# A change to a kernel

A Trainium2 kernel in Tile for eight cores. Each change is traced through the code before it is run; then its result is given, and at the end why.

## The inputs

From the reference program:

~~~python
D_MODEL = 1024
BATCH = 1
SEQ = 256
DEPTH = 1
N_META = 16
S5_GROUP = 16
S5_GROUPS = 32
S5_WIDTH = S5_GROUP * S5_GROUPS
S5_STATE = 64
DT_MIN = 0.001
DT_MAX = 0.1
HG_HEADS = 4
HG_HEAD_DIM = 128
HG_WIDTH = HG_HEADS * HG_HEAD_DIM
CHUNK = 64
N_BRANCH = 2
IN_WIDTH = S5_WIDTH + 4 * HG_WIDTH + N_BRANCH * D_MODEL
IN_SPLITS = (S5_WIDTH, S5_WIDTH + HG_WIDTH, S5_WIDTH + 2 * HG_WIDTH,
             S5_WIDTH + 3 * HG_WIDTH, S5_WIDTH + 4 * HG_WIDTH)
N_EXPERTS = 32
TOP_K = 4
D_EXPERT = D_MODEL
SWIGLU_ALPHA = 1.702
SWIGLU_LIMIT = 7.0
MOE_BLOCK = 256
EPS = 1e-6
kernel_name = "hybrid_s5_hgrn2_moe_meta"
~~~

The reference program's inputs, by name, type and shape, before any split over the cores:

~~~text
x: bfloat16 [1, 256, 1024]
meta_tokens: bfloat16 [16, 1024]
norm1_gain: bfloat16 [1, 1024]
w_in: bfloat16 [1, 1024, 4608]
s5_lambda_re: bfloat16 [1, 32, 64]
s5_lambda_im: bfloat16 [1, 32, 64]
s5_log_dt: bfloat16 [1, 32]
s5_b_re: bfloat16 [1, 32, 64, 16]
s5_b_im: bfloat16 [1, 32, 64, 16]
s5_c_re: bfloat16 [1, 32, 16, 64]
s5_c_im: bfloat16 [1, 32, 16, 64]
s5_d: bfloat16 [1, 32, 16]
s5_w_glu: bfloat16 [1, 512, 512]
hgrn_lb_logits: bfloat16 [2, 512]
hgrn_norm_gain: bfloat16 [1, 512]
w_branch_s5: bfloat16 [1, 512, 1024]
w_branch_hgrn: bfloat16 [1, 512, 1024]
w_out: bfloat16 [1, 1024, 1024]
norm2_gain: bfloat16 [1, 1024]
w_router: bfloat16 [1, 1024, 32]
b_router: bfloat16 [1, 32]
w_gate_up: bfloat16 [1, 32, 1024, 2048]
b_gate_up: bfloat16 [1, 32, 2048]
w_down: bfloat16 [1, 32, 1024, 1024]
b_down: bfloat16 [1, 32, 1024]
final_norm_gain: bfloat16 [1024]
~~~

## The kernel

This version passes the check below. Parts that the changes do not touch are left out, as marked.

~~~python
import contextlib
import math
import numpy as np
import concourse.bass as bass
from concourse.libnrt import PhysicalAddress, get_dma_mask_from_physical, logical_to_physical_core_id
from concourse import mybir
ALL = ("core_a", "core_b", "hbm")
F32 = mybir.dt.float32
BF16 = mybir.dt.bfloat16
I32 = mybir.dt.int32
U8 = mybir.dt.uint8
AF = mybir.ActivationFunctionType
OP = mybir.AluOpType
AX = mybir.AxisListType
CAP = 64
REST = 256 - CAP
RING1 = 11
RING2 = 4
T = 272
MAGIC = 12582912.0
TWO_PI = 6.2831845
SEGS = ((64, 0), (32, 512), (32, 768))
NSEG = len(SEGS)
GATHER = dict(repeat="R (q s) f -> S (R q) s f", sizes={"s": 8})
def input_shard_spec():
    return {
        "w_gate_up": (None, ALL, None, None),
        "w_down": (None, ALL, None, None),
# ... lines 29 to 45 left out
def _tables():
# ... lines 47 to 52 left out
    for k, v in f.items():
        off[k] = (o, o + v.shape[1])
        o += v.shape[1]
        cols.append(v.astype(np.float32))
    f32 = np.concatenate(cols, 1)
    return f32, off
def kernel(tc, ins, outs):
    nc = tc.nc
    out = outs[0]
    f32np, foff = _tables()
    t_f32 = nc.inline_tensor(f32np, name="tab_f32")
    V, S, G, PE, SP = nc.vector, nc.scalar, nc.gpsimd, nc.tensor, nc.sync
    def act(out, in_, func, **kw):
        return S.activation(out, in_, func, **kw)
    def tt(out, a, b, op, eng=None):
        return (eng or V).tensor_tensor(out=out, in0=a, in1=b, op=op)
    def ts(out, a, s1, s2, op0, op1=None, eng=None):
        if op1 is None:
            return (eng or V).tensor_scalar(out=out, in0=a, scalar1=s1, scalar2=None, op0=op0)
        return (eng or V).tensor_scalar(out=out, in0=a, scalar1=s1, scalar2=s2, op0=op0, op1=op1)
    def stt(out, a, s, b, op0, op1, **kw):
        return V.scalar_tensor_tensor(out=out, in0=a, scalar=s, in1=b, op0=op0, op1=op1, **kw)
    es = contextlib.ExitStack()
    with es:
        cp = es.enter_context(tc.sbuf_pool(name="const", bufs=1))
        wp = es.enter_context(tc.sbuf_pool(name="wts", bufs=RING1))
        pp = es.enter_context(tc.psum_pool(name="ps", bufs=8))
        def ct(shape, dt, name):
            return cp.tile(shape, dt, name=name)
        def ps(shape, name, dt=F32):
            return pp.tile(shape, dt, name=name, tag="ps")
        y1all = ct([64, 8, 256], BF16, "y1all")
        p2all = ct([128, 8, 256], BF16, "p2all")
        mall = ct([128, 8, 256], BF16, "mall")
        h1all = ct([128, 8, 256], BF16, "h1all")
        lgall = ct([128, 8, 66], F32, "lgall")
        rsall = [ct([128, 8, 2 * w], BF16, f"rsall{q}") for q, (w, _) in enumerate(SEGS)]
        h2all = [ct([128, 8 + 2 * (q == NSEG - 1), w + 2], F32, f"h2all{q}") for q, (w, _) in enumerate(SEGS)]
        vn = ct([128, 2, 192], BF16, "vn")
        hx = ct([128, 528], F32, "hx")
        exch = [vn, hx, y1all, p2all, mall, h1all, *rsall, *h2all, lgall]
        es.enter_context(tc.manual_schedule())
        cc = es.enter_context(
            tc.collective(
                replica_groups=[list(range(8))], shared_outs=[t[:] for t in exch], sems=7 + 2 * NSEG
            )
        )
        S.preload_act_table_set("exp_and_others")
        tcol = ct([128, T], F32, "tcol")
        G.iota(tcol[:], pattern=[[1, T]], base=0, channel_multiplier=0, allow_small_or_imprecise_dtypes=True)
        pcol = ct([128, 1], F32, "pcol")
        G.iota(pcol[:], pattern=[[0, 1]], base=0, channel_multiplier=1, allow_small_or_imprecise_dtypes=True)
        xr = ct([128, 2, 1024], BF16, "xr")
        xin = ins["x"][0].rearrange("(t p) c -> t p c", p=128)
        SP.dma_start(out=xr[:, 0], in_=xin[0])
        cf = ct([128, f32np.shape[1]], F32, "cf")
        SP.dma_start(out=xr[:, 1], in_=xin[1])
        wo = ct([128, 8, 128], BF16, "wo")
        SP.dma_start(out=wo[:], in_=ins["w_out"][0].rearrange("(p s) c -> p s c", s=8))
        gq = ct([20, 128], BF16, "gq")
        S.dma_start(out=gq[16:18], in_=ins["s5_lambda_re"][0].rearrange("(j g) p -> j (g p)", j=2))
        S.dma_start(out=gq[18:20], in_=ins["s5_lambda_im"][0].rearrange("(j g) p -> j (g p)", j=2))
        xm = ct([16, 1024], BF16, "xm")
        S.dma_start(out=xm[:], in_=ins["meta_tokens"][:, :])
        S.dma_start(out=gq[0:8], in_=ins["norm1_gain"][0].rearrange("(k p) -> k p", p=128))
        S.dma_start(out=gq[8:16], in_=ins["norm2_gain"][0].rearrange("(k p) -> k p", p=128))
        ldq = ct([2, 2], BF16, "ldq")
        G.dma_start(out=ldq[:], in_=ins["s5_log_dt"][0].rearrange("(j g) -> j g", j=2))
        wglu = ct([64, 8, 64], BF16, "wglu")
        G.dma_start(out=wglu[:], in_=ins["s5_w_glu"][0].rearrange("(p s) c -> p s c", s=8))
        G.dma_start(out=cf[:], in_=t_f32[:, :])
        pid = SP.partition_id()
        pidv = V.partition_id()
        own = pid * 64
        def swap(dst, src, sem):
            for arm in tc.SwitchCoreId([mybir.EngineType.Pool], n=128):
                peer = PhysicalAddress.from_phys(logical_to_physical_core_id(arm.logical ^ 1))
                cc.remote_dma(
                    dst, src, remote_sem=cc.sems[sem], pid=peer.pnc, routing_id=peer.rid,
                    dma_engine_mask=get_dma_mask_from_physical(arm.pa.phys, peer.phys),
                )
            cc.wait_inc(cc.sems[sem], 16, acquire=[dst])
        def C(name):
            a, b = foff[name]
            return cf[:, a:b]
        esA = contextlib.ExitStack()
        sp = esA.enter_context(tc.sbuf_pool(name="work", bufs=1))
        def wt(shape, dt, name, tag=None):
            return sp.tile(shape, dt, name=name, tag=tag or name)
        wi_ = wt([128, 8 * 576], BF16, "wi", tag="wi")
        def wiv(c, n):
            return wi_[:, 8 * c : 8 * c + 8 * n].rearrange("p (k c) -> p k c", k=8)
        win = ins["w_in"][0].rearrange("(k p) c -> p k c", p=128)
        uo_w, fq_w, v_w = wiv(0, 128), wiv(128, 128), wiv(256, 64)
        g_w = [wiv(320, 128), wiv(448, 128)]
        segs = [
            (uo_w[:, :, 0:64], own),
            (uo_w[:, :, 64:128], 2048 + own),
            (fq_w[:, :, 0:64], 1024 + own),
            (fq_w[:, :, 64:128], 512 + own),
            (v_w, 1536 + own),
            (g_w[0], 2560 + pid * 128),
            (g_w[1], 3584 + pid * 128),
        ]
        br = ct([128, 2, 16], BF16, "br")
        bi = ct([128, 2, 16], BF16, "bi")
        cr_ = ct([64, 64], BF16, "cr_")
        ci_ = ct([64, 64], BF16, "ci_")
        lbq = ct([2, 64], BF16, "lbq")
        for i, (dst, src) in enumerate(segs):
            SP.dma_start(out=dst, in_=win[:, :, bass.ds(src, dst.shape[2])])
        SP.dma_start(out=lbq[:], in_=ins["hgrn_lb_logits"][:, bass.ds(own, 64)])
        SP.dma_start(out=cr_[:], in_=ins["s5_c_re"][0].rearrange("g h p -> (g h) p"))
        SP.dma_start(out=ci_[:], in_=ins["s5_c_im"][0].rearrange("g h p -> (g h) p"))
        G.dma_start(out=br[:], in_=ins["s5_b_re"][0].rearrange("(j g) p h -> (g p) j h", j=2))
        G.dma_start(out=bi[:], in_=ins["s5_b_im"][0].rearrange("(j g) p h -> (g p) j h", j=2))
        hown = ct([128, 2, 128], BF16, "hown")
        wb = ct([128, 8, 128], BF16, "wb")
        SP.dma_start(out=wb[0:64], in_=ins["w_branch_s5"][0].rearrange("(p s) c -> p s c", s=8))
        SP.dma_start(out=wb[64:128], in_=ins["w_branch_hgrn"][0].rearrange("(p s) c -> p s c", s=8))
        wr = ct([128, 32], BF16, "wr")
        g2o = ct([128, 1], BF16, "g2o")
        row = ct([1, 160], BF16, "row")
        gfbr = ct([128, 160], BF16, "gfbr")
        gfo, brt = gfbr[:, 0:128], gfbr[:, 128:160]
        bgu = ct([8, 4, 256], BF16, "bgu")
        bdn = ct([32, 128], BF16, "bdn")
        pidg = G.partition_id()
        def late_loads():
            G.dma_start(out=wr[:], in_=ins["w_router"][0])
            G.dma_start(out=row[:, 128:160], in_=ins["b_router"][0].rearrange("(o c) -> o c", o=1))
            G.dma_start(out=bgu[:], in_=ins["b_gate_up"][0].rearrange("e (j r) -> j e r", j=8))
            o = 0
            for w, c in SEGS:
                sl = bass.ds(pidg * w + c, w)
                G.dma_start(out=bdn[:, o : o + w], in_=ins["b_down"][0][:, sl])
                G.dma_start(out=row[:, o : o + w], in_=ins["final_norm_gain"][sl].rearrange("(o c) -> o c", o=1))
                o += w
        stream, slots = [], []
        def paced(dst, src):
            d = SP.dma_start(out=dst, in_=src)
            if len(stream) >= 4:
                tc.add_manual_dep(
                    d.ins,
                    stream[-4].ins.name,
                    mybir.DependencyInfo(mybir.DependencyClass.Sync, mybir.DependencyReason.DATA),
                    reason="pace",
                )
            stream.append(d)
        def load_slot(i, pool, tag):
            e, q = divmod(i, 6)
            w = pool.tile([128, 4096], BF16, name="w", tag=tag)
# ... lines 205 to 211 left out
            elif e < 3:
                v = w[:].rearrange("p (j c) -> p j c", j=4)
                for j in range(4):
                    r = 512 * (q - 4) + 128 * j
                    paced(v[:, j, :], ins["w_down"][0, e, r : r + 128, :])
            else:
                v = w[:].rearrange("p (j c) -> p j c", j=8)
                src = ins["w_down"][0, e].rearrange("(j p) c -> p j c", p=128)
                if q == 4:
                    pieces = [(a, a + 2, 0, 512) for a in range(0, 8, 2)]
                else:
                    pieces = [(0, 4, 0, 256), (4, 8, 0, 256), (0, 4, 256, 512), (4, 6, 256, 512), (6, 8, 256, 512)]
                for a, b, c, d in pieces:
                    paced(v[:, a:b, c:d], src[:, a:b, 512 * (q - 4) + c : 512 * (q - 4) + d])
            slots.append(v)
        for i in range(RING1):
# ... lines 228 to 234 left out
        V.memset(eps[:], 1e-6)
        V.memset(vn[:, 1, 128:192], 0.0)
        quarter = ct([128, 1], F32, "quarter")
        V.memset(quarter[:], 0.25)
# ... lines 239 to 250 left out
        def warm_at(tile_, n):
            w = tile_[:].rearrange("p a b -> p (a b)")
            for _ in range(n):
                PE.matmul(w, ones[:], warm, start=True, stop=True)
        def warm_pe(n):
            w_ps = ps([128, 512], "w_ps")
            for _ in range(n):
                PE.matmul(w_ps[:], ones[:], warm, start=True, stop=True)
        PE.addr_align(256, offset=0, max_nops=0)
        warm_pe(5)
        ldb = ct([2, 2, 64], BF16, "ldb")
        V.tensor_copy(out=ldb[:], in_=ldq[:].unsqueeze(2).to_broadcast([2, 2, 64]))
        gt_ps = ps([128, 22], "gt_ps", BF16)
        PE.transpose(gt_ps[:, 0:20], gq[:], identb[0:20, 0:20])
# ... lines 265 to 271 left out
        def sm(name, n=2):
            s_[name] = wt([128, n], F32, "s5_" + name)
            return s_[name][:]
        dt, x_, th, e_, tx = sm("dt"), sm("x"), sm("th"), sm("e"), sm("tx")
        tu, nn, tri, trs = sm("tu"), sm("nn"), sm("tri", 6), sm("trs", 6)
        tur = tri[:, 0:2]
# ... lines 278 to 280 left out
        S.copy(out=g12[:], in_=gt_ps[:])
        act(dt, ldt, AF.Exp)
        act(junk[0:16], xm[:], AF.Square, accum_out=ssq[0:16, 2:3])
        stt(junk2[:], xr[:, 1], 1.0, xr[:, 1], OP.mult, OP.mult, accum_out=ssq[:, 1:2])
        m_, m2, rec, lrr, lii = sm("m"), sm("m2"), sm("rec"), sm("lrr"), sm("lii")
        lam_ops = [
            lambda: tt(m_, lr, lr, OP.mult),
            lambda: tt(m2, li, li, OP.mult),
            lambda: tt(m_, m_, m2, OP.add),
            lambda: V.reciprocal(out=rec, in_=m_),
            lambda: tt(lrr, lr, rec, OP.mult),
            lambda: tt(lii, li, rec, OP.mult),
        ]
        tri_ops = [
            lambda: tt(x_, lr, dt, OP.mult),
            lambda: tt(th, li, dt, OP.mult),
            lambda: ts(tu, th, 1.0 / (2 * math.pi), None, OP.mult),
            lambda: ts(nn, tu, MAGIC, MAGIC, OP.add, OP.subtract),
            lambda: tt(tur, tu, nn, OP.subtract),
            lambda: ts(tri[:, 4:6], tur, 0.5, None, OP.mult),
            lambda: ts(nn, tur, 0.25, MAGIC, OP.add, OP.add),
            lambda: ts(nn, nn, MAGIC, None, OP.subtract),
            lambda: stt(tri[:, 2:4], tur, 0.25, nn, OP.add, OP.subtract),
        ]
        for op in tri_ops:
# ... lines 306 to 309 left out
        act(e_, x_, AF.Exp)
        act(tx, x_, AF.Tanh, scale=0.5)
        act(trs, tri, AF.Sin, scale=TWO_PI)
        xn = wt([128, 2, 1024], BF16, "xn", tag="x4")
        xnm = wt([16, 1024], BF16, "xnm", tag="x2a")
        ts(xn[:, 0], xr[:, 0], r1[:, 0:1], None, OP.mult)
        ts(xn[:, 1], xr[:, 1], r1[:, 1:2], None, OP.mult)
        for op in lam_ops:
            op()
        ts(xnm[:], xm[:], r1[0:16, 2:3], None, OP.mult)
        ph = wt([128, 4, T], F32, "ph", tag="bigA")
        pn = wt([128, 4, T], F32, "pn", tag="bigB")
        for j in range(2):
            act(ph[:, j, :], tcol[:], AF.Copy, scale=tur[:, j : j + 1])
            act(ph[:, 2 + j, :], tcol[:], AF.Identity, scale=tur[:, j : j + 1], bias=quarter[:])
        em1 = sm("em1")
        ts(em1, e_, 1.0, None, OP.add, eng=G)
# ... lines 327 to 349 left out
        def b16(a):
            return a.unsqueeze(2).to_broadcast([128, 2, 16])
        tt(tmpb[:], bi[:], b16(cim), OP.mult, eng=G)
        tt(bbr[:], br[:], b16(cre), OP.mult, eng=G)
# ... lines 354 to 359 left out
        for j in range(2):
            for c, src in enumerate((bbr, bbi)):
                tt(
                    bd[:, j, c, :].rearrange("p (g h) -> p g h", g=4),
                    src[:, j, :].unsqueeze(1).to_broadcast([128, 4, 16]),
                    bm[:, j, :].unsqueeze(2).to_broadcast([128, 4, 16]),
                    OP.mult,
                    eng=G,
                )
        dsk = ct([64, 1], BF16, "dsk")
        G.dma_start(out=dsk[:], in_=ins["s5_d"][0].rearrange("g (h o) -> (g h) o", o=1))
        hgain = ct([128, 1], BF16, "hgain")
        G.dma_start(out=hgain[64:128, :], in_=ins["hgrn_norm_gain"][0].rearrange("(c o) -> c o", o=1))
        cx = wt([64, 2, 4, 64], BF16, "cx")
        for c, src in enumerate((cr_, ci_)):
            tt(
                cx[:, c],
                src[:].unsqueeze(1).to_broadcast([64, 4, 64]),
                C("cmaskC")[0:64].unsqueeze(2).to_broadcast([64, 4, 64]),
                OP.mult,
                eng=G,
# ... lines 381 to 385 left out
        for i, (n, lo) in enumerate(((128, 16), (128, 144), (16, 0))):
            for k in range(8):
                src = xn[:, i, 128 * k : 128 * k + 128] if n == 128 else xnm[:, 128 * k : 128 * k + 128]
                PE.transpose(tps[k // 2][:, k % 2, lo : lo + n], src, identb[0:n, 0:n])
        for k in range(4):
            act(xg[:, k], tps[k // 2][:, k % 2], AF.Copy, scale=g12[:, k : k + 1])
        for k in (4, 6):
            tt(
                xg[:, k : k + 2], tps[k // 2][:],
                g12[:, k : k + 2].unsqueeze(2).to_broadcast([128, 2, T]), OP.mult,
            )
        ts(pn[:], ph[:], MAGIC, MAGIC, OP.add, OP.subtract)
        tt(ph[:], ph[:], pn[:], OP.subtract)
        def proj(w, lo, name, p=None, ks=range(8)):
            p = p if p is not None else ps([w.shape[2], T - lo], name)[:]
            for k in ks:
                PE.matmul(p, w[:, k, :], xg[:, k, lo:T], start=(k == 0), stop=(k == 7))
            return p
        uo = proj(uo_w, 0, "uo")
        uT = wt([64, T], BF16, "uT")
        S.copy(out=uT[:], in_=uo[0:64, :])
        tab = wt([128, 4, T], F32, "tab")
        act(tab[:], ph[:], AF.Sin, scale=TWO_PI)
        S.preload_act_table_set("exp_and_others")
        tabb = wt([128, 4, 256], BF16, "tabb")
# ... lines 411 to 416 left out
        V.tensor_copy(out=bt[:], in_=bt_ps[:])
        fq = proj(fq_w, 0, "fq", ks=range(2))
        bu = []
        for i in range(4):
# ... lines 421 to 424 left out
        PE.matmul(lb_ps[:], lbq[:], pm[:], start=True, stop=True)
        act(lbt[:, 1:2], lb_ps[:], AF.Tanh, scale=0.5)
        proj(fq_w, 0, "fq", fq, range(2, 8))
        W = [wt([128, 4, T], F32, "W0", tag="bigA"), wt([128, 4, T], F32, "W1", tag="bigB")]
        for j in range(2):
# ... lines 430 to 436 left out
        G.tensor_copy(out=tabb[:], in_=tab[:, :, 16:])
        thf = wt([64, T], F32, "thf")
        act(thf[:], fq[0:64], AF.Tanh, scale=0.5)
        thq = wt([64, 256], F32, "thq")
        qT = wt([64, 256], F32, "qT")
        act(thq[:], fq[64:128, 16:], AF.Tanh, scale=0.5)
        S.copy(out=qT[:], in_=fq[64:128, 16:])
        tho = wt([128, 256], F32, "tho")
        act(tho[64:128], uo[64:128, 16:], AF.Tanh, scale=0.5)
        sgo = wt([128, 256], F32, "sgo")
        ts(lbt[:, 2:3], lbt[:, 1:2], -0.25, 0.25, OP.mult, OP.add)
        ts(lbt[:, 3:4], lbt[:, 2:3], -1.0, 1.0, OP.mult, OP.add)
        ts(lbt[:, 4:5], lbt[:, 2:3], -1.0, None, OP.mult)
        fT = wt([64, T], F32, "fT")[:]
        kT = wt([64, T], F32, "kT")[:]
        ts(fT, thf[:], lbt[:, 2:3], lbt[:, 3:4], OP.mult, OP.add)
        ts(kT, thf[:], lbt[:, 4:5], lbt[:, 2:3], OP.mult, OP.add, eng=G)
        stt(sgo[64:128], tho[64:128], 1.0, uo[64:128, 16:], OP.add, OP.mult)
        stt(qT[:], thq[:], 1.0, qT[:], OP.add, OP.mult)
        zz = [wt([128, 2, T], BF16, "zz0"), wt([128, 2, T], BF16, "zz1")]
        for j in range(2):
            rb = rr[:, j : j + 1].to_broadcast([128, T])
            for c in range(2):
                V.tensor_tensor_scan(
                    out=zz[j][:, c], data0=rb, data1=W[j][:, 2 * c], initial=0.0, op0=OP.mult, op1=OP.add
                )
        v_ps = ps([128, 3, 64], "v_ps")
        for i, (n, lo) in enumerate(((128, 16), (128, 144), (16, 0))):
            for k in range(8):
                PE.matmul(
                    v_ps[0:n, i, :], xg[:, k, lo : lo + n], v_w[:, k, :],
                    start=(k == 0), stop=(k == 7),
                )
        S.copy(out=vn[:, 1, 0:128].rearrange("p (t c) -> p t c", t=2), in_=v_ps[:, 0:2])
        S.copy(out=vn[0:16, 1, 128:192], in_=v_ps[0:16, 2])
        swap(vn[:, 0], vn[:, 1], 5 + 2 * NSEG)
        g_ps = ps([128, 2, 256], "g_ps")
        for i in range(2):
            proj(g_w[i], 16, "g", g_ps[:, i, :])
        ct_ps = ps([128, 4, 64], "ct_ps", BF16)
        for c in range(2):
            for j in range(2):
                PE.transpose(
                    ct_ps[:, 2 * c + j, :],
                    cx[:, c, 2 * j : 2 * j + 2, :].rearrange("p a b -> p (a b)"),
                    identb[0:64, 0:64],
                )
        ctr = wt([128, 2, 64], BF16, "ctr")
        nct = wt([128, 4, 64], BF16, "nct")
        S.copy(out=ctr[:], in_=ct_ps[:, 0:2, :])
        S.mul(nct[:], ct_ps[:], -1.0)
        gth = wt([128, 2, 256], F32, "gth")
        act(gth[:], g_ps[:], AF.Tanh, scale=0.5)
        hgt = wt([128, 9, T], F32, "hgt", tag="wi")
        lf, bT, e1, e2, exq, exk, exb = (hgt[0:64, i, :] for i in range(7))
        ro = hgt[:, 7, :]
        S.preload_act_table_set("natural_log_exp_and_others")
        act(lf, fT, AF.Ln)
        late_loads()
        pr = [wt([128, 4, 256], BF16, "pr0"), wt([128, 4, 256], BF16, "pr1")]
        y_ps = ps([64, 256], "y_ps")
        n = 0
        for j in range(2):
            cj, sj = tabb[:, 2 + j, :], tabb[:, j, :]
            zr, zi = zz[j][:, 0, 16:], zz[j][:, 1, 16:]
            tt(pr[j][:, 0], zr, cj, OP.mult)
            tt(pr[j][:, 1], zi, sj, OP.mult)
            tt(pr[j][:, 2], zr, sj, OP.mult)
            tt(pr[j][:, 3], zi, cj, OP.mult)
            for q, w in enumerate((ctr[:, j], nct[:, j], nct[:, 2 + j], nct[:, 2 + j])):
                PE.matmul(y_ps[:], w, pr[j][:, q, :], start=(n == 0), stop=(n == 7))
                n += 1
        xo_ps = ps([128, 2, 128], "xo_ps", BF16)
        G.tensor_copy(out=hown[:], in_=xr[:, :, bass.ds(pidg * 128, 128)])
        for t in range(2):
            PE.transpose(xo_ps[:, t, :], hown[:, t, :], identb[:])
        xoT = ct([128, 256], BF16, "xoT")
        S.copy(out=xoT[:].rearrange("p (t c) -> p t c", t=2), in_=xo_ps[:])
        warm_pe(16)
        qd, kd, qi, ko = (hx[:].bitcast(BF16)[:, o : o + n] for o, n in ((0, 256), (256, 256), (512, 256), (768, T)))
        exd = hx[:, 520:528]
        yf = wt([64, 256], F32, "yf")
        yc = wt([64, 256], F32, "yc")
# ... lines 520 to 523 left out
        b3 = bT[:, 16:].rearrange("p (c l) -> p c l", l=32)
        e13 = e1[:, 0:256].rearrange("p (c l) -> p c l", l=32)
        tt(e13, b3, b3[:, :, 15:16].to_broadcast([64, 8, 32]), OP.subtract)
        ts(e1[:, 0:256], e1[:, 0:256], 80.0, -80.0, OP.min, OP.max)
        tt(
            e2[:, 16:].rearrange("p (c l) -> p c l", l=32),
            b3[:, :, 31:32].to_broadcast([64, 8, 32]), b3, OP.subtract, eng=G,
        )
        tt(e2[:, 0:16], bT[:, 15:16].to_broadcast([64, 16]), bT[:, 0:16], OP.subtract, eng=G)
        act(exb[:, 0:256], bT[:, 16:], AF.Exp)
        act(exq[:, 0:256], e1[:, 0:256], AF.Exp)
        act(exk[:, 0:256], e1[:, 0:256], AF.Exp, scale=-1.0)
        act(e2, e2, AF.Exp)
        tt(y3[:], yc[:], yc[:], OP.mult)
        ts(y3[:], y3[:], 0.044715, 1.0, OP.mult, OP.add)
        exb3 = exb[:, 0:256].rearrange("p (c l) -> p c l", l=32)
        V.tensor_copy(out=exd[0:64].unsqueeze(2), in_=exb3[:, :, 31:32])
        tt(qi[0:64], qT[:], exb[:, 0:256], OP.mult)
        tt(qd[0:64], qT[:], exq[:, 0:256], OP.mult)
        tt(kd[0:64], kT[:, 16:], exk[:, 0:256], OP.mult)
        tt(ko[0:64], kT, e2, OP.mult)
        swap(hx[64:128], hx[0:64], 6 + 2 * NSEG)
        tt(y3[:], y3[:], yc[:], OP.mult)
        act(y3[:], y3[:], AF.Exp, scale=-2.0 * math.sqrt(2.0 / math.pi))
        act(y3[:], y3[:], AF.Ln, bias=1.0)
        act(y3[:], y3[:], AF.Exp, scale=-1.0)
        p1 = wt([64, 256], BF16, "p1")
        tt(p1[:], yf[:], y3[:], OP.mult)
        cc.remote_dma_broadcast_einops(y1all[:], p1[:], remote_sem=cc.sems[0], **GATHER)
        cc.wait_inc(cc.sems[0], 16, acquire=[y1all[:]])
        wrf = ct([128, 32], F32, "wrf")
        V.tensor_copy(out=g2o[:], in_=g12[:, bass.ds(pidv + 8, 1)])
        tt(wrf[:], wr[:], g2o[:].to_broadcast([128, 32]), OP.mult)
        usb = ct([128, 128], BF16, "usb")
        ts(usb[:], tcol[:, 0:128], pcol[:], None, OP.is_gt)
        am = ct([128, 4, 32], U8, "am")
        stt(
            am[:], tcol[:, 0:128].rearrange("p (c l) -> p c l", c=4), pcol[:],
            C("cmask").unsqueeze(2).to_broadcast([128, 4, 32]), OP.is_ge, OP.mult,
        )
        bone = ct([8, 8, CAP], BF16, "bone")
        V.tensor_copy(out=bone[:], in_=identb[0:8, 0:8].unsqueeze(2).to_broadcast([8, 8, CAP]))
        vb = wt([128, 2, 4, 128], BF16, "vb", tag="x4")
        for t in range(2):
            for h in range(2):
                tt(
                    vb[:, t, :, 64 * h : 64 * h + 64],
                    vn[:, h, 64 * t : 64 * t + 64].unsqueeze(1).to_broadcast([128, 4, 64]),
                    C("cmask").unsqueeze(2).to_broadcast([128, 4, 64]),
                    OP.mult,
                    eng=G,
                )
        a_ps = ps([128, 2, 128], "a_ps")
        for t in range(2):
            sl = slice(128 * t, 128 * t + 128)
            PE.matmul(a_ps[:, t], kd[:, sl], qd[:, sl], start=True, stop=True)
        kot_ps = ps([128, 3, 128], "kot_ps", BF16)
        PE.transpose(kot_ps[:, 0, :], ko[:, 16:144], identb[:])
        PE.transpose(kot_ps[:, 1, :], ko[:, 144:272], identb[:])
        PE.transpose(kot_ps[0:16, 2, :], ko[:, 0:16], identb[:])
        kot = wt([128, 3, 128], BF16, "kot")
# ... lines 585 to 588 left out
        kvm = ps([128, 128], "kvm")
        PE.matmul(kvm[:], kot[0:16, 2, :], vn[0:16, :, 128:192], start=True, stop=True)
        kvs = []
        for t in range(2):
# ... lines 593 to 602 left out
        for t in range(2):
            for h in range(2):
                PE.matmul(
                    o_ps[64 * h : 64 * h + 64, 128 * t : 128 * t + 128],
                    vn[:, h, 64 * t : 64 * t + 64], asb[:, t, :],
                    start=(t == 0), stop=False, skip_group_check=True,
                )
        z_ps = ps([64, 256], "z_ps")
        zc = wt([64, 256], F32, "zc")
        def step(c):
            stt(st[:, c + 1], st[:, c], exd[:, c : c + 1], kvs[c // 4][:, c % 4], OP.mult, OP.add)
        def inter(c):
            S.copy(out=sb[:, c], in_=st[:, c] if c else kvm[:])
            PE.matmul(
                o_ps[:, 32 * c : 32 * c + 32], sb[:, c], qi[:, 32 * c : 32 * c + 32],
                start=False, stop=(c == 7), skip_group_check=True,
            )
        for c in range(5):
            step(c)
            warm_pe(1)
            inter(c)
        for r in range(8):
            PE.matmul(z_ps[:], wglu[:, r, :], y1all[:, r, :], start=(r == 0), stop=(r == 7))
        for c in range(5, 8):
            if c < 7:
                step(c)
            inter(c)
        osq = wt([128, 256], BF16, "osq")
        act(osq[:], o_ps[:], AF.Square)
        os_ps = ps([128, 256], "os_ps")
        PE.matmul(os_ps[:], ones[:], osq[:], start=True, stop=True)
        p2 = wt([128, 256], BF16, "p2")
        ts(zc[:], z_ps[:], -43.0, None, OP.max)
        act(zc[:], zc[:], AF.Exp, scale=-1.0)
        act(zc[:], zc[:], AF.Ln, bias=1.0)
        act(zc[:], zc[:], AF.Exp, scale=-1.0)
        act(ro[64:128, 0:256], os_ps[64:128], AF.Ln, scale=0.25 / 128, bias=eps[64:128])
        act(ro[64:128, 0:256], ro[64:128, 0:256], AF.Exp, scale=-0.5)
        tt(p2[0:64], zc[:], p1[:], OP.mult)
        hg4 = ct([128, 1], F32, "hg4")
        ts(hg4[64:128], hgain[64:128], 0.25, None, OP.mult)
        tt(sgo[64:128], sgo[64:128], o_ps[64:128], OP.mult)
        stt(p2[64:128], sgo[64:128], hg4[64:128], ro[64:128, 0:256], OP.mult, OP.mult)
        for h in (slice(0, 64), slice(64, 128)):
            cc.remote_dma_broadcast_einops(p2all[h], p2[h], remote_sem=cc.sems[1], **GATHER)
        cc.wait_inc(cc.sems[1], 32, acquire=[p2all[:]])
        warm_pe(12)
        bs_ps = ps([128, 256], "bs_ps")
        bh_ps = ps([128, 256], "bh_ps")
        for r in range(8):
            PE.matmul(bs_ps[:], wb[0:64, r, :], p2all[0:64, r, :], start=(r == 0), stop=(r == 7))
        for r in range(8):
            PE.matmul(bh_ps[:], wb[64:128, r, :], p2all[64:128, r, :], start=(r == 0), stop=(r == 7))
        mg = wt([128, 256], BF16, "mg")
        stt(gth[:, 0], gth[:, 0], 1.0, bs_ps[:], OP.add, OP.mult)
        stt(gth[:, 1], gth[:, 1], 1.0, bh_ps[:], OP.add, OP.mult)
        tt(mg[:], gth[:, 0], gth[:, 1], OP.add)
        cc.remote_dma_broadcast_einops(mall[:], mg[:], remote_sem=cc.sems[2], **GATHER)
        cc.wait_inc(cc.sems[2], 16, acquire=[mall[:]])
        esA.close()
        sp = es.enter_context(tc.sbuf_pool(name="work2", bufs=1, reuse_waits="tile"))
        wp2 = es.enter_context(tc.sbuf_pool(name="wts2", bufs=RING2, reuse_waits="tile"))
        for i in range(RING1, RING1 + RING2):
            load_slot(i, wp2, "w2")
# ... lines 667 to 670 left out
        for r in range(8):
            PE.matmul(dt_ps[:], wo[:, r, :], mall[:, r, :], start=(r == 0), stop=(r == 7))
        h1T = wt([128, 256], F32, "h1T")
        stt(h1T[:], dt_ps[:], 0.5, xoT[:], OP.mult, OP.add)
# ... lines 675 to 682 left out
        for t in range(2):
            for r in range(8):
                PE.matmul(
                    dh_ps[:, t, :], mall[:, r, 128 * t : 128 * t + 128], wo[:, r, :],
                    start=(r == 0), stop=(r == 7),
                )
        lgm = wt([128, 66], F32, "lgm")
        V.tensor_copy(out=lgm[:], in_=lg_ps[:].rearrange("p t c -> p (t c)"))
        cc.remote_dma_broadcast_einops(lgall[:], lgm[:], remote_sem=cc.sems[4], repeat="R p f -> S p R f")
        h1o = wt([128, 256], BF16, "h1o")
        stt(
            h1o[:], dh_ps[:].rearrange("p t c -> p (t c)"), 0.5,
            hown[:].rearrange("p t c -> p (t c)"), OP.mult, OP.add,
        )
        cc.remote_dma_broadcast_einops(h1all[:], h1o[:], remote_sem=cc.sems[3], repeat="R p f -> S p R f")
        cc.wait_inc(cc.sems[4], 16, acquire=[lgall[:]])
        cc.wait_inc(cc.sems[3], 16, acquire=[h1all[:]])
        bg_ps = ps([128, 3, 2, 8], "bg_ps", BF16)
        for e in range(3):
# ... lines 702 to 713 left out
        V.tensor_reduce(
            out=lgs[:].rearrange("p t c -> p (t c)"),
            in_=lgall[:].rearrange("p r x -> p x r"),
            axis=AX.X, op=OP.add,
        )
        r2 = wt([128, 2], F32, "r2")
        act(r2[:].unsqueeze(2), lgs[:, :, 32:33], AF.Ln, scale=1.0 / 1024, bias=eps[:])
        act(r2[:], r2[:], AF.Exp, scale=-0.5)
        lg = wt([128, 2, 32], F32, "lg")
        m8 = wt([128, 2, 8], F32, "m8")
# ... lines 724 to 728 left out
        mskb = wt([128, 2, 4], BF16, "mskb")
        own4 = bass.ds(pidv * 4, 4)
        for t in range(2):
            stt(lg[:, t, :], lgs[:, t, 0:32], r2[:, t : t + 1], brt, OP.mult, OP.add)
# ... lines 733 to 739 left out
        PE.matmul(rk_ps[:, 1, :], ones[:], mskb[:, 0, :], start=False, stop=True)
        ts(negm[:].unsqueeze(2), m8[:, :, 0:1], -1.0, None, OP.mult)
        for t in range(2):
            act(wts[:, t, :], lg[:, t, :], AF.Exp, bias=negm[:, t : t + 1])
# ... lines 744 to 751 left out
        for t in range(2):
            tt(
                sel0[:, t], iota.unsqueeze(1).to_broadcast([128, 4, CAP]),
                rk[:, t, :].unsqueeze(2).to_broadcast([128, 4, CAP]), OP.is_equal,
            )
            ts(sel[:, t], sel0[:, t], r2[:, t : t + 1], None, OP.mult)
        S.preload_act_table_set("exp_and_others")
        xe = wt([128, 8, 4, CAP], BF16, "xe")
        h13 = h1all[:].rearrange("p r (t c) -> p r t c", t=2)
        for k in range(8):
            x_ps = ps([128, 4 * CAP], "x_ps")
            for t in range(2):
                rhs = sel[:, t].rearrange("p e c -> p (e c)")
                PE.matmul(x_ps[:], h13[:, k, t, :], rhs, start=(t == 0), stop=(t == 1))
            dst = xe[:, k].rearrange("p e c -> p (e c)")
            if k % 2:
                act(dst, x_ps[:], AF.Copy, scale=g12[:, 8 + k : 9 + k])
            else:
                ts(dst, x_ps[:], g12[:, 8 + k : 9 + k], None, OP.mult)
        ct_ps2 = ps([128, 4], "ct_ps2")
        for t in range(2):
# ... lines 773 to 784 left out
        wtb = wt([128, 2, 32], BF16, "wtb")
        tt(wts[:], wts[:], rden[:].unsqueeze(2).to_broadcast([128, 2, 32]), OP.mult)
        V.tensor_copy(out=wtb[:], in_=wts[:])
        wlh = wt([128, 2, 4], F32, "wlh")
        ts(wlh[:], wts[:, :, own4], 0.5, None, OP.mult)
        h1s = [wt([128, 2, 2, w], BF16, f"h1s{q}") for q, (w, _) in enumerate(SEGS)]
        for q, (w, c) in enumerate(SEGS):
            b = 128 // w
            hv = h1all[:, c // 128 : (c + 8 * w) // 128].rearrange("p k (t b c) -> p k t b c", t=2, b=b)
            for t in range(2):
                V.tensor_copy(
                    out=h1s[q][:, 0, t, :].unsqueeze(1).unsqueeze(1),
                    in_=hv[:, bass.ds(pidv // b, 1), t, bass.ds(pidv % b, 1), :],
                )
        for t in range(2):
            tt(
                selw[:, t], sel0[:, t], wlh[:, t, :].unsqueeze(2).to_broadcast([128, 4, CAP]),
                OP.mult, eng=G,
            )
# ... lines 804 to 820 left out
        def bias_terms():
            bt_ps2 = ps([128, 2, 128], "bt_ps2")
            for t in range(2):
                PE.matmul(bt_ps2[:, t, :], wlT[:, t, :], bdn[:], start=True, stop=True)
            for q, (w, _) in enumerate(SEGS):
                o = (0, 64, 96)[q]
                V.tensor_copy(out=h1s[q][:, 1], in_=bt_ps2[:, :, o : o + w])
        def gate_up(e, middle):
            if e == 3:
                return gate_up_last(middle)
            g = ps([128, 8, CAP], "g")
            u = ps([128, 8, CAP], "u")
            for k in range(8):
# ... lines 834 to 836 left out
                for j in range(8):
                    for q, dst in enumerate((g, u)):
                        PE.matmul(
                            dst[:, j, :], w[:, q, 128 * j : 128 * j + 128], xe[:, k, e, :],
                            start=(k == 0 and j == 0), stop=(k == 7), skip_group_check=True,
                        )
            ga = sp.tile([128, 8, CAP], F32, name="ga")
            up = sp.tile([128, 8, CAP], F32, name="up")
            th_ = sp.tile([128, 8, CAP], F32, name="th_")
            hd_ = sp.tile([128, 8, CAP], BF16, name="hd_", bufs=2)
            tmps.append((ga, up, th_))
            for q, (dst, src) in enumerate(((ga, g), (up, u))):
                b = bgT[:, e, q, :].unsqueeze(2).to_broadcast([128, 8, CAP])
                tt(dst[:], src[:], b, OP.add)
                if q == 0:
                    ts(ga[:], ga[:], 7.0, None, OP.min)
                    act(th_[:], ga[:], AF.Tanh, scale=0.851)
            ts(up[:], up[:], 7.0, -7.0, OP.min, OP.max)
            stt(th_[:], th_[:], 1.0, ga[:], OP.add, OP.mult)
            stt(hd_[:], up[:], 1.0, th_[:], OP.add, OP.mult)
            return hd_
        def gate_up_last(middle):
            e = 3
# ... lines 860 to 881 left out
            ga = sp.tile([128, 8, CAP], F32, name="ga")
            up = sp.tile([128, 8, CAP], F32, name="up")
            th_ = sp.tile([128, 8, CAP], F32, name="th_")
            hd_ = sp.tile([128, 8, CAP], BF16, name="hd_", bufs=2)
            tmps.append((ga, up, th_))
            halves = [slice(0, 4), slice(4, 8)]
            for i, h in enumerate(halves):
                if i == 0:
                    S.copy(out=up[:, h], in_=gu[i][1][:])
                ts(ga[:, h], gu[i][0][:], 7.0, None, OP.min)
                act(th_[:, h], ga[:, h], AF.Tanh, scale=0.851)
            ts(up[:, 0:4], up[:, 0:4], 7.0, -7.0, OP.min, OP.max, eng=G)
            for i, h in enumerate(halves):
# ... lines 895 to 897 left out
                stt(hd_[:, h], up[:, h], 1.0, th_[:, h], OP.add, OP.mult)
            return hd_
        ex = wt([128, 2, 1024], BF16, "ex")
        G.memset(ex[:], 0.0)
        def overflow(fb, cpt, tmp):
            groups = [(a, min(128, REST - a)) for a in range(0, REST, 128)]
            def flat(tile_, n):
                return tile_[:].rearrange("p a b c -> p (a b c)")[:, 0:n]
            s0 = flat(selw, 2 * REST).rearrange("p (t c) -> p t c", t=2)
            sl2 = flat(sel, 2 * REST).rearrange("p (t c) -> p t c", t=2)
            cw2 = flat(sel0, 512).rearrange("p (q t c) -> p q t c", q=2, t=2)
            xe2 = p2all[:, :, 0:REST]
            hd2 = wt([128, 8, REST], BF16, "hd2")
            ga2, up2, th2 = (x[:].rearrange("p a b -> p (a b)")[:, 0:REST] for x in tmp)
            ye2 = wt([128, 2, 256], BF16, "ye2")
            wq = mall[:]
            rke = wt([128, 2, 2], F32, "rke")
            hk = wt([128, 256], BF16, "hk")
# ... lines 916 to 918 left out
            with tc.For_i(0, 4, 1) as e:
                V.tensor_copy(out=rke[:, :, 0:1], in_=rk[:, :, bass.ds(e, 1)])
                V.tensor_copy(out=rke[:, :, 1:2], in_=wlh[:, :, bass.ds(e, 1)])
                V.tensor_copy(out=bge[:].unsqueeze(1), in_=bgu[:, bass.ds(e, 1), :])
                cps = cpt[:, 0:4, :].rearrange("p (q t) c -> p q t c", q=2)
                for t in range(2):
# ... lines 925 to 931 left out
                with tc.For_i(0, 8, 1) as k:
                    xp = fb[:, 0:REST]
                    V.tensor_copy(out=hk[:].unsqueeze(1), in_=h1all[:, bass.ds(k, 1), :])
                    V.tensor_copy(out=gk[:], in_=g12[:, bass.ds(k + 8, 1)])
                    for t in range(2):
                        PE.matmul(xp, hk[:, 128 * t : 128 * t + 128], sl2[:, t], start=(t == 0), stop=(t == 1))
                    ts(xe2[:, bass.ds(k, 1), :], xp.unsqueeze(1), gk[:], None, OP.mult)
                with tc.For_i(0, 8, 1) as j:
                    V.tensor_copy(out=bj[:].unsqueeze(1), in_=bone[:, bass.ds(j, 1), 0:1].to_broadcast([8, 1, REST]))
                    G.dma_start(
                        out=wq,
                        in_=ins["w_gate_up"][0, bass.ds(e, 1), :, bass.ds(j * 256, 256)].rearrange(
                            "o (k p) c -> p (o k) c", p=128
                        ),
# ... lines 946 to 981 left out
        class Down:
            def __init__(self, e, hd_):
                self.e, self.hd, self.tmp = e, hd_, tmps[-1]
            def mm(self):
                yT = self.yT = ps([128, 8, CAP], "yT")
                for j in range(8):
                    w = slots[6 * self.e + 4 + j // 4][:, j % 4, :]
                    for m in range(8):
                        PE.matmul(
                            yT[:, m, :], w[:, 128 * m : 128 * m + 128], self.hd[:, j, :],
                            start=(j == 0 and m == 0), stop=(j == 7), skip_group_check=True,
                        )
                self.ys = sp.tile([128, 8, CAP], BF16, name="ys")
                V.tensor_copy(out=self.ys[:, 0:4], in_=yT[:, 0:4])
                S.copy(out=self.ys[:, 4:8], in_=yT[:, 4:8])
            def tr(self):
                lo = CAP * (self.e % 2)
                ty = self.ty = ps([128, 8, 128], "ty", BF16)
                for m in range(8):
                    PE.transpose(ty[lo : lo + CAP, m, :], self.ys[:, m, :], identb[:])
                yv = yes[self.e // 2][lo : lo + CAP].rearrange("p (m c) -> p m c", m=8)
                V.tensor_copy(out=yv[:, 0:4], in_=ty[lo : lo + CAP, 0:4])
                S.copy(out=yv[:, 4:8], in_=ty[lo : lo + CAP, 4:8])
        def acc(q, t):
            return accs[(q, t)][:]
        def combine(pair, ye, q, first, last):
            w, c = SEGS[q]
            for t in range(2):
                if first:
                    accs[(q, t)] = ps([128, 8 * w], "acc")
                PE.matmul(
                    acc(q, t), cw[:, pair, t, :], ye[:, c : c + 8 * w],
                    start=first, stop=last, skip_group_check=True,
                )
# ... lines 1016 to 1029 left out
            def weights(q, js):
                for j in js:
                    for m in range(ms[q]):
                        PE.matmul(
                            yT[q][:, m, :], slots[22 + q][:, j, 128 * m : 128 * m + 128], hd_[:, j, :],
                            start=(j == 0 and m == 0), stop=(j == 7), skip_group_check=True,
                        )
            def turn(q):
                for m in range(ms[q]):
                    PE.transpose(ty[q][CAP:128, m, :], ys[q][:, m, :], identb[:])
                o = 512 * q
                yv = ye[CAP:128, o : o + 128 * ms[q]].rearrange("p (m c) -> p m c", m=ms[q])
                S.copy(out=yv, in_=ty[q][CAP:128, 0 : ms[q]])
            def tokens(js):
                for j in js:
                    PE.matmul(
                        yc[CAP:128, :], hd_[:, j, :], slots[23][:, j, 256:512], start=(j == 0), stop=(j == 7)
                    )
# ... lines 1048 to 1062 left out
        def send_part(q):
            w, _ = SEGS[q]
            part = wt([128, 8, 2, w], BF16, f"part{q}", tag=("ga", "th_", "up")[q])
            for t in range(2):
                src = acc(q, t).rearrange("p (s c) -> p s c", s=8)
                (V.tensor_copy if t == (q < 2) else S.copy)(out=part[:, :, t, :], in_=src)
            cc.remote_dma_broadcast_einops(
                rsall[q][:], part[:].rearrange("p s t c -> p s (t c)"),
                remote_sem=cc.sems[5 + q], rearrange="R p S f -> S p R f",
            )
        D = [Down(0, gate_up(0, {}))]
# ... lines 1074 to 1089 left out
        def red(q, t):
            return r_ps[q][:, t, :] if q == 1 else r_ps[q][t][:]
        def partials(q):
            w = SEGS[q][0]
            cc.wait_inc(cc.sems[5 + q], 16, acquire=[rsall[q][:]])
            terms = [h1s[q][:, i].rearrange("p t c -> p (t c)") for i in range(2)]
            terms += [rsall[q][:, c, :] for c in range(8)]
# ... lines 1097 to 1128 left out
        for q, (w, _) in enumerate(SEGS):
            cc.wait_inc(cc.sems[5 + NSEG + q], 16, acquire=[h2all[q][:, 0:8]])
            w2 = SEGS[2][0]
            dst = h2all[2][:, 8 + q, w2 : w2 + 2] if q < 2 else ss3[:]
# ... lines 1133 to 1151 left out
~~~

## The check

Each version is built for the chip and then run in the instruction-level simulator with its race detector on. The run must end, and the outputs must be finite and agree with the reference within bounds. A version can fail by a data race, a semaphore race, a deadlock, NaN or inf, wrong values, a read of memory that it has not written, or a refusal by the build. The simulator fills memory that was never written with NaN and refuses most reads of bytes that still belong to an earlier tile. Tile gives a tile its slot at its first write; tiles of one tag take their slots in the order in which the code first writes them, while other ready work may be reordered; a deadlock over slots is found when the kernel is built.

## Change 1, to the kernel above

~~~diff
--- before.py
+++ after.py
@@ -90,13 +90,19 @@
         h2all = [ct([128, 8 + 2 * (q == NSEG - 1), w + 2], F32, f"h2all{q}") for q, (w, _) in enumerate(SEGS)]
         vn = ct([128, 2, 192], BF16, "vn")
         hx = ct([128, 528], F32, "hx")
-        exch = [vn, hx, y1all, p2all, mall, h1all, *rsall, *h2all, lgall]
+        gsw = ct([128, 2, 256], BF16, "gsw")
+        gpeer = ct([128, 256], BF16, "gpeer")
+        exch = [vn, hx, gsw, gpeer, y1all, p2all, mall, h1all, *rsall, *h2all, lgall]
         es.enter_context(tc.manual_schedule())
         cc = es.enter_context(
             tc.collective(
-                replica_groups=[list(range(8))], shared_outs=[t[:] for t in exch], sems=7 + 2 * NSEG
+                replica_groups=[list(range(8))], shared_outs=[t[:] for t in exch], sems=8 + 2 * NSEG
             )
         )
+        esA = contextlib.ExitStack()
+        sp = esA.enter_context(tc.sbuf_pool(name="work", bufs=1))
+        def wt(shape, dt, name, tag=None):
+            return sp.tile(shape, dt, name=name, tag=tag or name)
         S.preload_act_table_set("exp_and_others")
         tcol = ct([128, T], F32, "tcol")
         G.iota(tcol[:], pattern=[[1, T]], base=0, channel_multiplier=0, allow_small_or_imprecise_dtypes=True)
@@ -112,7 +118,7 @@
         gq = ct([20, 128], BF16, "gq")
         S.dma_start(out=gq[16:18], in_=ins["s5_lambda_re"][0].rearrange("(j g) p -> j (g p)", j=2))
         S.dma_start(out=gq[18:20], in_=ins["s5_lambda_im"][0].rearrange("(j g) p -> j (g p)", j=2))
-        xm = ct([16, 1024], BF16, "xm")
+        xm = wt([16, 1024], BF16, "xm")
         S.dma_start(out=xm[:], in_=ins["meta_tokens"][:, :])
         S.dma_start(out=gq[0:8], in_=ins["norm1_gain"][0].rearrange("(k p) -> k p", p=128))
         S.dma_start(out=gq[8:16], in_=ins["norm2_gain"][0].rearrange("(k p) -> k p", p=128))
@@ -128,31 +134,26 @@
             for arm in tc.SwitchCoreId([mybir.EngineType.Pool], n=128):
                 peer = PhysicalAddress.from_phys(logical_to_physical_core_id(arm.logical ^ 1))
                 cc.remote_dma(
-                    dst, src, remote_sem=cc.sems[sem], pid=peer.pnc, routing_id=peer.rid,
+                    dst, src(1 - arm.logical % 2) if callable(src) else src, remote_sem=cc.sems[sem], pid=peer.pnc, routing_id=peer.rid,
                     dma_engine_mask=get_dma_mask_from_physical(arm.pa.phys, peer.phys),
                 )
             cc.wait_inc(cc.sems[sem], 16, acquire=[dst])
         def C(name):
             a, b = foff[name]
             return cf[:, a:b]
-        esA = contextlib.ExitStack()
-        sp = esA.enter_context(tc.sbuf_pool(name="work", bufs=1))
-        def wt(shape, dt, name, tag=None):
-            return sp.tile(shape, dt, name=name, tag=tag or name)
         wi_ = wt([128, 8 * 576], BF16, "wi", tag="wi")
         def wiv(c, n):
             return wi_[:, 8 * c : 8 * c + 8 * n].rearrange("p (k c) -> p k c", k=8)
         win = ins["w_in"][0].rearrange("(k p) c -> p k c", p=128)
         uo_w, fq_w, v_w = wiv(0, 128), wiv(128, 128), wiv(256, 64)
-        g_w = [wiv(320, 128), wiv(448, 128)]
+        g_w = wiv(320, 256)
         segs = [
             (uo_w[:, :, 0:64], own),
             (uo_w[:, :, 64:128], 2048 + own),
             (fq_w[:, :, 0:64], 1024 + own),
             (fq_w[:, :, 64:128], 512 + own),
             (v_w, 1536 + own),
-            (g_w[0], 2560 + pid * 128),
-            (g_w[1], 3584 + pid * 128),
+            (g_w, 2560 + (pid % 2) * 1024 + ((pid >> 1) & 3) * 256),
         ]
         br = ct([128, 2, 16], BF16, "br")
         bi = ct([128, 2, 16], BF16, "bi")
@@ -472,7 +473,7 @@
         swap(vn[:, 0], vn[:, 1], 5 + 2 * NSEG)
         g_ps = ps([128, 2, 256], "g_ps")
         for i in range(2):
-            proj(g_w[i], 16, "g", g_ps[:, i, :])
+            proj(g_w[:, :, 128 * i : 128 * i + 128], 16, "g", g_ps[:, i, :])
         ct_ps = ps([128, 4, 64], "ct_ps", BF16)
         for c in range(2):
             for j in range(2):
@@ -486,7 +487,7 @@
         S.copy(out=ctr[:], in_=ct_ps[:, 0:2, :])
         S.mul(nct[:], ct_ps[:], -1.0)
         gth = wt([128, 2, 256], F32, "gth")
-        act(gth[:], g_ps[:], AF.Tanh, scale=0.5)
+        act(gsw[:], g_ps[:], AF.Tanh, scale=0.5)
         hgt = wt([128, 9, T], F32, "hgt", tag="wi")
         lf, bT, e1, e2, exq, exk, exb = (hgt[0:64, i, :] for i in range(7))
         ro = hgt[:, 7, :]
@@ -551,6 +552,7 @@
         tt(p1[:], yf[:], y3[:], OP.mult)
         cc.remote_dma_broadcast_einops(y1all[:], p1[:], remote_sem=cc.sems[0], **GATHER)
         cc.wait_inc(cc.sems[0], 16, acquire=[y1all[:]])
+        swap(gpeer[:], lambda h: gsw[:, h], 7 + 2 * NSEG)
         wrf = ct([128, 32], F32, "wrf")
         V.tensor_copy(out=g2o[:], in_=g12[:, bass.ds(pidv + 8, 1)])
         tt(wrf[:], wr[:], g2o[:].to_broadcast([128, 32]), OP.mult)
@@ -632,6 +634,8 @@
         os_ps = ps([128, 256], "os_ps")
         PE.matmul(os_ps[:], ones[:], osq[:], start=True, stop=True)
         p2 = wt([128, 256], BF16, "p2")
+        G.tensor_copy(out=gth[:, bass.ds(pidg % 2, 1)], in_=gsw[:, bass.ds(pidg % 2, 1)])
+        G.tensor_copy(out=gth[:, bass.ds(1 - pidg % 2, 1)], in_=gpeer[:].unsqueeze(1))
         ts(zc[:], z_ps[:], -43.0, None, OP.max)
         act(zc[:], zc[:], AF.Exp, scale=-1.0)
         act(zc[:], zc[:], AF.Ln, bias=1.0)
~~~

### Trace

1. Hunks in the diff's order.
   - `gsw` [128,2,256] BF16 and `gpeer` [128,256] BF16 join the const pool and `exch`. `sems` goes from 7+2·3=13 to 14.
   - The `work` pool, `esA` and `wt` open earlier, right after the collective.
   - `xm` moves from const to `work`, tag "xm".
   - `swap` accepts a callable source, evaluated per arm.
   - `g_w` becomes one [128,8,256] view, and one load replaces two.
   - The `proj` calls slice `g_w`.
   - The tanh goes to `gsw` instead of `gth`.
   - A third `swap` uses semaphore 7+2·NSEG=13, after the y1 gather.
   - Two Pool copies fill `gth` through offsets from `pidg`.

2. Semaphore indices. Gathers use 0 to 4, `5 + q` gives 5,6,7, and `5 + NSEG + q` gives 8,9,10. `5 + 2 * NSEG`=11 is vn, `6 + 2 * NSEG`=12 is hx, and the new one is 13. With 14 allocated, 13 is the last and nobody else names it. It gets one increment of 16, from the single peer write, against one wait for 16. The Trainium skill's page on DMA warns that two DMAs in flight on one semaphore can satisfy a wait early; here only one DMA ever uses number 13.

3. The weight view. `wiv(320, 256)` is `wi_[:, 2560:4608]`, 2048 elements, seen as 8×256. The tile is 8·576=4608 wide, so it ends exactly at the end. `v_w` occupies 2048:2560, so there is no overlap. The six segments cover 1024+1024+512+2048=4608 elements, hence every byte of the tile is loaded.

4. The source columns, `2560 + (pid % 2) * 1024 + ((pid >> 1) & 3) * 256`. Core 0: 2560. Core 1: 3584. Core 3: 2560+1024+256=3840. Core 6: 2560+768=3328. Core 7: 4352, and 4352+256=4608. IN_WIDTH is 512+2048+2048=4608, so core 7 ends on the boundary. Does the builder accept `>>` and `&` on the id? The printed code uses only `*`, `+`, `//` and `%` on such values; the operators cannot be confirmed from the text, and the mask 3 bounds the term explicitly.

5. Which gate each half holds. Core 2k computes branch 0, with half i holding columns 256k+128i, that is, those of core 2k+i. Core 2k+1 computes branch 1 for the same columns. The old code wanted on core r branch b at 128r. On core 0: own branch 0, half 0; missing branch 1, half 0. On core 1: own branch 1, half 1; missing branch 0, half 1.

6. What is sent. `src(1 - arm.logical % 2)`: core 0 sends `gsw[:, 1]` (branch 0, core 1's columns); core 1 sends `gsw[:, 0]` (branch 1, core 0's columns). Core 7 sends half 0 to core 6, which is branch 1 at 768, core 6's columns. Could logical id and `partition_id` disagree in parity? The vn swap pairs `arm.logical ^ 1` while its columns come from `own = pid * 64`, with two 64-wide halves making one 128-wide head, so pairing by id already has to agree; parity itself rests on the same numbering.

7. Assembly on the receiver. Core 0: `gth[:, 0]` from `gsw[:, 0]`, `gth[:, 1 - 0]` from `gpeer`. Core 1: `gth[:, 1]` from `gsw[:, 1]`, `gth[:, 0]` from `gpeer`. These match step 5 for both parities. Shapes: `bass.ds(...,1)` leaves [128,1,256] on both sides, and `gpeer[:].unsqueeze(1)` is [128,1,256]. `1 - pidg % 2` needs subtraction from an integer; its values are 0 and 1, in bounds. That this form builds is not shown elsewhere.

8. Engine legality. The Pool copies go SBUF to SBUF, BF16 to F32. `g_ps` in PSUM is read only by ACT, so Pool never touches PSUM. `pidg` is a Pool value used in Pool instructions, and `pid` an SP value used in an SP load. The matmul stationary slice is a unit-step 128 run in each k row.

9. Is `g_ps` still accumulated properly? It is 2·256·4=2048 bytes, one bank. Group i=0 runs its eight k steps fully before i=1 starts, so the later clearing of bits loses no partial sum. ACT reads after both.

10. Is `gsw` complete before it is sent? `act(gsw[:], g_ps[:], AF.Tanh, scale=0.5)` precedes the swap in the text, and the Pool DMA reads `gsw`; Tile orders that by the tile access. Neither half is written again, so no overwrite can meet the outgoing transfer.

11. Is `gpeer` read before arrival? The wait is `cc.wait_inc(cc.sems[sem], 16, acquire=[dst])` with dst `gpeer[:]`, and the only reader is the second Pool copy, later in the text. No local instruction writes `gpeer`, and it is in `exch`, so its address is shared as vn's is. Early arrival therefore lands on bytes with no other owner.

12. `gth` now gets its first write late. Its tag is its own, so no slot is contended. The readers are `stt(gth[:, 0], ...)` and `stt(gth[:, 1], ...)` on VectorE, after both copies in the text. Could the two runtime offsets leave a half unwritten? They are p and 1−p, so both are filled. The Pool copies work within each core's own partitions, so the skill's page on GPSIMD about cores running ahead of one another does not bite between them; the VectorE reader waits through Tile.

13. Deadlock. Each core's gate send needs its tanh and, at most, the earlier y1 gather, whose sends come before its wait on all cores. The peer's send depends on nothing this core does after its own wait. No cycle appears even if the wait stands on the Pool queue. The later p2 gather then depends on earlier work only.

14. The moved pool. `wt` looks up `sp` when called, so `work` is used until `sp` is rebound to `work2`. Printed uses of `xm` are the load, the square and `ts(xnm[:], xm[:], ...)`, all before `esA.close()`. The collective is entered before `work` in both versions, and const tiles were already created after `work` opened. `hgt` with tag "wi" still waits for the same readers of `wi_`.

15. Space. Const: +1024+512−2048=−512 bytes. `work`: +2048. During the first phase the sum grows by 1536; after `esA.close()` it falls by 512. `_tables` and other tiles are partly left out, so the total cannot be formed. A refusal is possible only if the first phase is within 1.5 KiB of the limit.

16. Is `callable(src)` false for the other two calls? They pass slices such as `vn[:, 1]`, which are only indexed or given methods in the text. A callable slice would break the build, but nothing printed suggests it.

17. Precision. The tanh is rounded to BF16, about 2^-9 near 1, before `1 + tanh`. The product ends in `mg`, already BF16, and both factors pass through BF16 operands elsewhere. The rounding is of the same order as that in place; a flipped top-4 choice is a small risk.

18. Weighing. No certain fault was met. The residual risks are the builder's acceptance of the new id arithmetic, first-phase space and routing sensitivity. The riskiest new access is Pool's read of `gpeer`, closed by `cc.wait_inc(cc.sems[sem], 16, acquire=[dst])` on a semaphore of its own. The forecast is that this version should pass.

Verdict before the run: it passes the check (chance of passing: 79 in 100).

### Result

The version passed the check.

## Why change 1 passed

A near version was refused by the build:

~~~text
ValueError: Not enough space for pool "wts2" with 32 kb per partition, max_allocated=0 in MemoryType.SB. There was 30.5 kb per partition left
Pool allocated at kernel.py:747
~~~

From that version to this one:

~~~diff
--- before.py
+++ after.py
@@ -100,4 +100,8 @@
             )
         )
+        esA = contextlib.ExitStack()
+        sp = esA.enter_context(tc.sbuf_pool(name="work", bufs=1))
+        def wt(shape, dt, name, tag=None):
+            return sp.tile(shape, dt, name=name, tag=tag or name)
         S.preload_act_table_set("exp_and_others")
         tcol = ct([128, T], F32, "tcol")
@@ -115,5 +119,5 @@
         S.dma_start(out=gq[16:18], in_=ins["s5_lambda_re"][0].rearrange("(j g) p -> j (g p)", j=2))
         S.dma_start(out=gq[18:20], in_=ins["s5_lambda_im"][0].rearrange("(j g) p -> j (g p)", j=2))
-        xm = ct([16, 1024], BF16, "xm")
+        xm = wt([16, 1024], BF16, "xm")
         S.dma_start(out=xm[:], in_=ins["meta_tokens"][:, :])
         S.dma_start(out=gq[0:8], in_=ins["norm1_gain"][0].rearrange("(k p) -> k p", p=128))
@@ -138,8 +142,4 @@
             a, b = foff[name]
             return cf[:, a:b]
-        esA = contextlib.ExitStack()
-        sp = esA.enter_context(tc.sbuf_pool(name="work", bufs=1))
-        def wt(shape, dt, name, tag=None):
-            return sp.tile(shape, dt, name=name, tag=tag or name)
         wi_ = wt([128, 8 * 576], BF16, "wi", tag="wi")
         def wiv(c, n):
~~~

The tightest place is SBUF space when `wts2` opens. Its four slots of `[128, 4096]` BF16 take 4·8192 = 32768 bytes per partition, the 32 kb in the message. The change adds `gsw` (2·256·2 = 1024 bytes) and `gpeer` (512 bytes) to the const pool, which lives to the end: 1.5 KiB.

The near version kept `xm = ct([16, 1024], BF16, "xm")` and had 30.5 kb left, short by the same 1.5. Here `xm = wt([16, 1024], BF16, "xm")` puts those 2048 bytes in `work`, which `esA.close()` ends before `work2` and `wts2` open. By that arithmetic 32.5 kb are left; no message prints this figure. `work` opens earlier only because the load of `xm` comes earlier. The rule, a pool must fit in what is left, comes from the message.

The exchange holds because core 0 sends `gsw[:, 1]` and core 1 `gsw[:, 0]`, which are the halves their peers lack. `acquire=[dst]` makes the copy from `gpeer` wait for the count on a semaphore of its own.

The simulator run settles nothing about a chip; that is not run.

The trace in hindsight. Step 15 decided it: const falls by 512 bytes, so the phase after `esA.close()` has more room than in the kernel before the change. It did not single out `wts2` as the tight pool, and the last step listed only first-phase space among the residual risks and called Pool's read of `gpeer` the riskiest new access.

Step 12 is incomplete: "The readers are `stt(gth[:, 0], ...)` and `stt(gth[:, 1], ...)`" omits `tt(mg[:], gth[:, 0], gth[:, 1], OP.add)`, also later than both copies.

The result settles the doubts of steps 4, 7 and 16 about building (`>>`, `&`, `1 - pidg % 2`, `callable`), the first-phase space of step 15, which rested on left-out lines, and, for the test's inputs, the rounding of step 17. Step 13 left open where the wait stands; by default `wait_inc` executes nothing and holds no engine.

To carry over. When a change adds tiles to a pool that lives to the end of the kernel, add up the bytes in each phase separately, against the pool that opens last, and check whether a tile used only early has moved to a pool that closes first.
